# A change to a kernel

A Trainium2 kernel in Tile for eight cores. Each change is traced through the code before it is run; then its result is given, and at the end why.

## The inputs

From the reference program:

~~~python
D_MODEL = 1024
BATCH = 1
SEQ = 2048
DEPTH = 1
CTX_LEN = 256
GRID_W = 64
ROPE_THETA = 10000.0
Q_BLOCK = 128
LN_EPS = 1e-5
RMS_EPS = 1e-6
SUBLN_EPS = 1e-5
MLA_HEADS = 8
MLA_NOPE = 64
MLA_ROPE = 32
MLA_V = 64
MLA_Q_LORA = 384
MLA_KV_LORA = 256
MLA_WIDTH = MLA_HEADS * MLA_V
MLA_SCALE = (MLA_NOPE + MLA_ROPE) ** -0.5
DIFF_HEADS = 4
DIFF_HD = 64
DIFF_WIDTH = DIFF_HEADS * 2 * DIFF_HD
DIFF_SCALE = DIFF_HD ** -0.5
IN_SPLITS = (
    MLA_Q_LORA,
    MLA_KV_LORA,
    MLA_ROPE,
    MLA_WIDTH,
    DIFF_WIDTH,
    DIFF_WIDTH,
    DIFF_WIDTH,
    DIFF_WIDTH,
    2 * D_MODEL,
)
N_IN = sum(IN_SPLITS)
IN_OFFSETS = tuple(int(o) for o in np.cumsum(IN_SPLITS)[:-1])
ALPHA = (2 * DEPTH) ** 0.25
BETA = (8 * DEPTH) ** -0.25
kernel_name = "hybrid_mla_diffattn_dit_layer"
_drawn_inputs = setup_float32
def setup_float32(seed: int = 0) -> dict:
    key = jax.random.key(0)
    ks = jax.random.split(key, 20)
    nrm = lambda k, shape, s: jax.random.normal(k, shape, jnp.float32) * s
    L, D = DEPTH, D_MODEL
    return {
        "x": nrm(ks[0], (BATCH, SEQ, D), 1.0),
        "c": nrm(ks[1], (BATCH, D), 1.0),
        "ctx": nrm(ks[2], (BATCH, CTX_LEN, D), 1.0),
        "c_ctx": nrm(ks[3], (D,), 1.0),
        "w_mod": nrm(ks[4], (L, D, 3 * D), 0.5 * D ** -0.5),
        "b_mod": nrm(ks[5], (L, 3 * D), 0.01),
        "w_in": nrm(ks[6], (L, D, N_IN), D ** -0.5),
        "mla_q_norm": 1.0 + nrm(ks[7], (L, MLA_Q_LORA), 0.01),
        "mla_kv_norm": 1.0 + nrm(ks[8], (L, MLA_KV_LORA), 0.01),
        "w_uq": nrm(ks[9], (L, MLA_Q_LORA, MLA_HEADS * (MLA_NOPE + MLA_ROPE)), MLA_Q_LORA ** -0.5),
        "w_ukv": nrm(ks[10], (L, MLA_KV_LORA, MLA_HEADS * (MLA_NOPE + MLA_V)), MLA_KV_LORA ** -0.5),
        "diff_lambda": nrm(ks[11], (L, 4, DIFF_HD), 0.1),
        "diff_subln": 1.0 + nrm(ks[12], (L, 2 * DIFF_HD), 0.01),
        "w_oa": nrm(ks[13], (L, MLA_WIDTH, D), BETA * MLA_WIDTH ** -0.5),
        "w_ob": nrm(ks[14], (L, DIFF_WIDTH, D), BETA * DIFF_WIDTH ** -0.5),
        "w_out": nrm(ks[15], (L, D, D), BETA * D ** -0.5),
        "ln_g": 1.0 + nrm(ks[16], (L, D), 0.01),
        "ln_b": nrm(ks[17], (L, D), 0.01),
    }
def setup_float32(seed=0):
    import zlib
    import numpy as np
    out = dict(_drawn_inputs(seed))
    spreads = {}
    factors = {'ctx': 8.0,
     'c_ctx': 8.0,
     'b_mod': 8.0,
     'mla_q_norm': 8.0,
     'mla_kv_norm': 8.0,
     'w_uq': 8.0,
     'w_ukv': 6.794,
     'diff_lambda': 8.0,
     'diff_subln': 64.0,
     'w_oa': 6.748,
     'ln_g': 31.871,
     'ln_b': 32.84,
     'w_ob': 3.148}
    for name, (base, spread) in spreads.items():
        noise = np.random.default_rng([zlib.crc32(name.encode()), seed]).standard_normal(out[name].shape)
        drawn = base * np.exp(spread * noise) if base else spread * noise
        out[name] = __import__('jax').numpy.asarray(drawn.astype(out[name].dtype))
    for name, factor in factors.items():
        out[name] = (out[name] * factor).astype(out[name].dtype)
    return out
def setup_inputs():
    return {k: jnp.asarray(v).astype(jnp.bfloat16) for k, v in setup_float32(0).items()}
~~~

## The kernel

This version passes the check below. Parts that the changes do not touch are left out, as marked.

~~~python
import numpy as np
from contextlib import ExitStack
from concourse import mybir
import concourse.bass as bass
from concourse.kernels.custom_comms.mesh import tile_mesh_allgather_device, tile_mesh_alltoall_device
F32 = mybir.dt.float32
R32 = mybir.dt.float32r
BF = mybir.dt.bfloat16
ACT = mybir.ActivationFunctionType
ALU = mybir.AluOpType
AX = mybir.AxisListType
ALL = ("core_a", "core_b", "hbm")
GROUPS = [list(range(8))]
MLA_SCALE = 96.0 ** -0.5
DIFF_SCALE = 64.0 ** -0.5
ALPHA = 2.0 ** 0.25
def input_shard_spec():
    return {
        "x": (None, ALL, None),
        "w_mod": (None, None, ALL),
        "b_mod": (None, ALL),
    }
def _rope_rows(d_dim, half, tok):
    inv = 10000.0 ** (-np.arange(half, dtype=np.float64) / half)
    pos = [tok // 64, tok % 64]
    ang = np.zeros((d_dim, len(tok)))
    for d in range(d_dim):
        ang[d] = pos[d // (2 * half)] * inv[d % half]
    return np.cos(ang), np.sin(ang)
def _rope_perm(d_dim, half):
    p = np.zeros((d_dim, d_dim))
    for d in range(d_dim):
        if d % (2 * half) < half:
            p[d + half, d] = -1.0
        else:
            p[d - half, d] = 1.0
    return p
def kernel(tc, ins, outs):
# ... lines 39 to 43 left out
    for r in range(8):
# ... lines 45 to 47 left out
        td.append(np.tile(np.stack([cd, sd], 1)[:, :, None, :], (2, 1, 2, 1)))
        tq.append(np.tile(np.stack([cq_, sq_], 1), (4, 1, 1)))
# ... lines 50 to 57 left out
    E = mybir.EngineType
    with ExitStack() as st:
        per = st.enter_context(tc.sbuf_pool(name="per", bufs=1, side="left"))
        wgp = st.enter_context(tc.sbuf_pool(name="wgp", bufs=3, side="left"))
        wk = st.enter_context(tc.sbuf_pool(name="wk", bufs=2, side="left"))
        PE_ = tc.sbuf_pool(name="pe", bufs=1, side="right")
        pe = PE_.__enter__()
        WS = tc.sbuf_pool(name="wsm", bufs=3, side="right")
        wsm = WS.__enter__()
        PA = tc.sbuf_pool(name="pa", bufs=1, side="right")
        pa_ = PA.__enter__()
        PG = tc.psum_pool(name="psg0", bufs=8)
        psg0 = PG.__enter__()
        gen_pool = [psg0]
        st.enter_context(tc.manual_schedule(engines={E.PE, E.DVE, E.Activation, E.Pool, E.SP}))
        U = lambda f, *a: (lambda: f(*a))
        def gen(shape, dtype=F32, name="g"):
            return gen_pool[0].tile(shape, dtype, name=name, tag="g")
        def wtile(n, name="wg"):
            return wgp.tile([128, 8, n], BF, name=name, tag="wg")
        def stile(shape, name):
            return wsm.tile(shape, BF, name=name, tag="ws")
        def hold(t, src):
            nc.vector.tensor_copy(t, src)
        cin = per.tile([128, 2, 8], BF, name="cin")
        nc.sync.dma_start(out=cin[:, 0, :], in_=ins["c"][0].rearrange("(p k) -> p k", k=8))
        nc.sync.dma_start(out=cin[:, 1, :], in_=ins["c_ctx"].rearrange("(p k) -> p k", k=8))
        bm = per.tile([1, 384], BF, name="bm")
        nc.sync.dma_start(out=bm[:], in_=ins["b_mod"][0:1, :])
        wm = stile([128, 8, 384], "wm")
        nc.sync.dma_start(out=wm[:], in_=ins["w_mod"][0].rearrange("(p k) n -> p k n", k=8))
        xo = per.tile([128, 2, 1024], BF, name="xo")
        nc.sync.dma_start(out=xo[:], in_=ins["x"][0].rearrange("(i p) d -> p i d", p=128))
        cstb = per.tile([128, 3, 128], BF, name="cstb")
        nc.sync.dma_start(out=cstb[:], in_=cst_d[:, :, :])
        idb, prd = cstb[:, 0, :], cstb[:, 1, :]
        co = pa_.tile([128, 2, 1024], BF, name="co")
        nc.sync.dma_start(out=co[:], in_=ins["ctx"][0].rearrange("(i p) d -> p i d", p=128))
        QTd = per.tile([128, 2048], BF, name="QTd")
        KTd = per.tile([128, 2304], BF, name="KTd")
        Vd = per.tile([128, 18, 129], BF, name="Vd")
        QT = per.tile([97, 2048], R32, name="QT")
        KT = per.tile([97, 2304], R32, name="KT")
        Vm = per.tile([128, 18, 65], BF, name="Vm")
        onf = pe.tile([128, 256], F32, name="onf")
        nc.gpsimd.memset(onf[:], 1.0)
        one4 = per.tile([1, 2, 2], BF, name="one4")
        nc.vector.memset(one4[:], 0.0)
        nc.vector.memset(one4[:, :, 0:1], 1.0)
        onesb = per.tile([128, 128], BF, name="onesb")
        nc.vector.memset(onesb[:], 1.0)
        nc.vector.memset(Vd[:, 0:2, 128:129], 1.0)
        nc.vector.memset(Vm[:, 0:2, 64:65], 1.0)
        nc.vector.memset(QTd[64:128, :], 0.0)
        ones = pe.tile([128, 2], R32, name="ones")
        nc.vector.tensor_copy(ones[:], onf[:, 0:2])
        th = per.tile([128, 2, 8], F32, name="th")
        nc.scalar.activation(th[:], cin[:], ACT.Tanh, scale=0.5)
        s2 = per.tile([128, 2, 8], F32, name="s2")
        nc.vector.scalar_tensor_tensor(s2[:], th[:], 1.0, cin[:], op0=ALU.add, op1=ALU.mult)
        nc.vector.tensor_scalar(s2[:], s2[:], 0.5, None, op0=ALU.mult)
        sc = per.tile([128, 8, 2, 2], BF, name="sc")
        nc.vector.tensor_copy(sc[:, :, :, 0], s2[:].rearrange("p v k -> p k v"))
# ... lines 121 to 129 left out
        m6 = per.tile([128, 3, 2], F32, name="m6")
        nc.vector.tensor_reduce(m6[:], pm[:], axis=AX.X, op=ALU.add)
        mod8 = per.tile([128, 8, 6], F32, name="mod8")
# ... lines 133 to 136 left out
        qnb = pe.tile([128, 5], BF, name="qnb")
        wc1 = stile([128, 8, 288], "wc1")
        wc2 = stile([128, 8, 384], "wc2")
        tabd = pe.tile([128, 2, 2, 256], BF, name="tabd")
        tabq = pe.tile([128, 2, 256], F32, name="tabq")
        wdk, wdq, wdv = wtile(512, "wdk"), wtile(512, "wdq"), wtile(512, "wdv")
        wukv = stile([128, 2, 8, 128], "wukv")
        wukvR = pe.tile([128, 2, 1024], R32, name="wukvR")
        wuqR = pe.tile([128, 3, 768], R32, name="wuqR")
        wcr = pe.tile([128, 2, 128], R32, name="wcr")
# ... lines 147 to 160 left out
        idf = per.tile([128, 128], F32, name="idf")
        nc.vector.tensor_copy(idf[:], idb)
        prq = pe.tile([128, 128], R32, name="prq")
        nc.vector.tensor_copy(prq[:], cstb[:, 2, :])
        xT = pa_.tile([128, 2, 8, 128], BF, name="xT")
        cT = pa_.tile([128, 2, 8, 128], BF, name="cT")
# ... lines 167 to 176 left out
        mod = per.tile([128, 24, 2], F32, name="mod")
        nc.vector.tensor_copy(mod[:].rearrange("p b v -> p (b v)"), mod8[:].rearrange("p r s -> p (r s)"))
        nc.vector.tensor_scalar(mod[:, 8:16, :], mod[:, 8:16, :], 1.0, None, op0=ALU.add)
        wcR = pa_.tile([128, 8, 672], R32, name="wcR")
        hr = pa_.tile([128, 8, 512], R32, name="hr")
        hball = per.tile([128, 8, 512], BF, name="hball")
# ... lines 183 to 189 left out
        craw = pa_.tile([128, 2, 512], F32, name="craw")
# ... lines 191 to 197 left out
        for t in range(2):
            csq = wk.tile([128, 512], R32, name="csq", tag="w1")
# ... lines 200 to 202 left out
        kraw = pa_.tile([128, 256], R32, name="kraw")
# ... lines 204 to 208 left out
        qn = pe.tile([128, 5], F32, name="qn")
        nc.vector.tensor_copy(qn[:], qnb[:])
        cqR = pe.tile([128, 3, 256], R32, name="cqR")
        csqq = []
        for t in range(3):
# ... lines 214 to 216 left out
            csq = wk.tile([128, 256], R32, name="csq", tag=("w2", "w2", "w3")[t])
# ... lines 218 to 228 left out
        ka = pa_.tile([128, 256], F32, name="ka")
        kb = pa_.tile([128, 256], F32, name="kb")
        krs = pe.tile([128, 256], R32, name="krs")
        def rsqrt_steps(dst, src, n, eps, t):
# ... lines 233 to 241 left out
            for _ in range(3):
                steps.append(lambda: v.scalar_tensor_tensor(t[0], dst, -0.5, x, op0=ALU.mult, op1=ALU.mult))
                steps.append(lambda: v.tensor_tensor(t[0], t[0], dst, op=ALU.mult))
                steps.append(lambda: v.scalar_tensor_tensor(dst, t[0], 1.5, dst, op0=ALU.add, op1=ALU.mult))
            return steps
        def rsqrt(*a):
            for f in rsqrt_steps(*a):
                f()
        sK = pe.tile([64, 8, 256], BF, name="sK")
        sQ = pe.tile([64, 8, 256], BF, name="sQ")
        sV = pe.tile([128, 8, 2, 129], BF, name="sV")
        sMV = pe.tile([128, 8, 2, 65], BF, name="sMV")
        nc.gpsimd.memset(sV[:, :, :, 128:129], 1.0)
        nc.gpsimd.memset(sMV[:, :, :, 64:65], 1.0)
        def qk_mm(w, jj):
            pq_ = gen([128, 2, 256])
            for b in range(2):
                j = 2 * jj + b
                for k in range(8):
                    nc.tensor.matmul(pq_[:, b, :], w[:, k, j * 128:(j + 1) * 128], hball[:, k, 256:512], start=(k == 0), stop=(k == 7))
            qk = wk.tile([128, 2, 256], BF, name="qk", tag="w1")
            nc.scalar.copy(qk[:], pq_[:])
            return qk, jj
        def qk_rope(st_, dst, between=()):
            qk, jj = st_
# ... lines 267 to 269 left out
            t1 = wk.tile([128, 2, 256], BF, name="t1", tag="w2")
            nc.vector.tensor_tensor(t1[:], qk[:], tabd[:, 0], op=ALU.mult)
            between[0]()
            t2 = wk.tile([128, 2, 256], BF, name="t2", tag="w3")
# ... lines 274 to 282 left out
        rc6 = pe.tile([128, 3, 6], F32, name="rc6")
# ... lines 284 to 293 left out
        for i in range(6):
            dg = pa_.tile([128, 128], F32, name=f"dgr{i}")
            nc.vector.tensor_scalar(dg[:], idf[:], rc6[:, 2, i:i + 1], None, op0=ALU.mult)
            dgs.append(dg)
        def v_mm(t):
            pv = gen([128, 4, 128])
            for k in range(8):
                nc.tensor.matmul(pv[:].rearrange("p a b -> p (a b)"), hball[:, k, 256 + t * 128:384 + t * 128], wdv[:, k, :], start=(k == 0), stop=(k == 7))
            nc.scalar.copy(sV[:, 0::2, t, 0:128], pv[:])
            nc.scalar.copy(sV[:, 1::2, t, 0:128], pv[:])
# ... lines 304 to 330 left out
        ckv = pe.tile([128, 2, 512], R32, name="ckv")
        for t in range(2):
            nc.vector.scalar_tensor_tensor(ckv[:, t, :], craw[:, t, :], qn[:, 3 + t:4 + t], rkv[:], op0=ALU.mult, op1=ALU.mult)
        rq = pe.tile([128, 2, 256], F32, name="rq")
# ... lines 335 to 339 left out
        PS = tc.sbuf_pool(name="ps", bufs=1, side="right")
        ps_ = PS.__enter__()
        sMK = ps_.tile([64, 8, 256], R32, name="sMK")
        sMQ = ps_.tile([96, 8, 256], R32, name="sMQ")
        def exchange(pairs):
            with tc.collective(replica_groups=GROUPS, shared_outs=[o for o, _ in pairs], sems=len(pairs)) as cc:
                for (o, i), sem in zip(pairs, cc.sems):
                    if len(i.shape) == 3:
                        cc.remote_dma_broadcast_einops(o, i, remote_sem=sem, rearrange="R p S f -> S p R f")
                    else:
                        cc.remote_dma_broadcast_einops(o, i, remote_sem=sem, repeat="R p f -> S p R f")
                for (o, _), sem in zip(pairs, cc.sems):
                    cc.wait_inc(sem, 16, acquire=[o])
        exchange([(KTd[0:64, 256:2304].rearrange("d (r i) -> d r i", r=8), sK[:]),
                  (QTd[0:64, :].rearrange("d (r i) -> d r i", r=8), sQ[:]),
                  (Vd[:, 2:18, :].rearrange("p (r t) d -> p r (t d)", r=8), sV[:].rearrange("p h t d -> p h (t d)"))])
        for jj in range(2):
# ... lines 357 to 377 left out
        def mla_rope():
            pr_ = gen([128, 2, 256])
            for b in range(2):
                for k in range(3):
                    nc.tensor.matmul(pr_[:, b, :], wuqR[:, k, b * 128:(b + 1) * 128], cqR[:, k, :], start=(k == 0), stop=(k == 2))
            qs = ps_.tile([128, 2, 256], R32, name="qs")
            nc.vector.tensor_tensor(qs[:], pr_[:], rq[:], op=ALU.mult)
            ta = ps_.tile([128, 2, 256], F32, name="ta")
            for b in range(2):
                nc.gpsimd.tensor_tensor(ta[:, b, :], qs[:, b, :], tabq[:, 0, :], op=ALU.mult)
            fs["rope"] = qs, ta
        def mla_nope(jj):
            pn = gen([128, 2, 256])
            for b in range(2):
                j = 2 * jj + b
                for k in range(3):
                    nc.tensor.matmul(pn[:, b, :], wuqR[:, k, 256 + j * 128:384 + j * 128], cqR[:, k, :], start=(k == 0), stop=(k == 2))
            for o in range(2):
                nc.vector.tensor_tensor(sMQ[0:64, 4 * jj + o:4 * jj + o + 3:2, :], pn[64 * o:64 * o + 64], rq[64 * o:64 * o + 64], op=ALU.mult)
        def mla_rope_end():
            qs, ta = fs["rope"]
            prt = gen([128, 2, 256])
            nc.tensor.matmul(prt[:], prq[:], qs[:], start=True, stop=True)
            tb = ps_.tile([128, 2, 256], F32, name="tb")
            for b in range(2):
                nc.vector.tensor_tensor(tb[:, b, :], prt[:, b, :], tabq[:, 1, :], op=ALU.mult)
            for hh in range(4):
                nc.vector.tensor_tensor(sMQ[64:96, hh:hh + 5:4, :], ta[32 * hh:32 * hh + 32], tb[32 * hh:32 * hh + 32], op=ALU.add)
        fs = {}
# ... lines 407 to 415 left out
        scr = per.tile([1, 16], BF, name="scr")
        def after(i, src):
            nc.sync.dma_start(out=scr[0:1, i:i + 1], in_=src)
        def gate_load(b):
            base = (672, 2720, 3232, 3744, 4256, 4768)[b]
            wgs[b] = wtile(512)
            nc.sync.dma_start(out=wgs[b][:], in_=w_in[:, :, base:base + 512])
        after(0, sV[0:1, 7, 1, 0:1])
        gate_load(0)
        PS.__exit__(None, None, None)
        WS.__exit__(None, None, None)
        PE_.__exit__(None, None, None)
        PG.__exit__(None, None, None)
        p2 = st.enter_context(tc.sbuf_pool(name="p2", bufs=1, side="left"))
        pp = st.enter_context(tc.sbuf_pool(name="pp", bufs=3, side="left"))
        pst = st.enter_context(tc.psum_pool(name="pst", bufs=2))
        psa = st.enter_context(tc.psum_pool(name="psa", bufs=2))
        psg = st.enter_context(tc.psum_pool(name="psg", bufs=2))
        gen_pool[0] = psg
        gT = p2.tile([128, 8, 256], BF, name="gT")
        thT = p2.tile([128, 16, 256], BF, name="thT")
        def gate_unit(b, jj):
            box = {}
            def mm(i, k0):
                if "p" not in box:
                    box["p"] = gen([128, 2, 256])
                j = 2 * jj + i
                for k in range(k0, k0 + 4):
                    nc.tensor.matmul(box["p"][:, i, :], wgs[b][:, k, j * 128:(j + 1) * 128], hball[:, k, 256:512], start=(k == 0), stop=(k == 7))
            def end():
                pg, j0 = box["p"], b * 4 + 2 * jj
                if b < 2:
                    tg = wk.tile([128, 2, 256], F32, name="tg", tag="w2")
                    nc.scalar.activation(tg[:], pg[:], ACT.Tanh, scale=0.5)
                    nc.vector.scalar_tensor_tensor(gT[:, j0:j0 + 2, :], tg[:], 1.0, pg[:], op0=ALU.add, op1=ALU.mult)
                else:
                    nc.scalar.activation(thT[:, j0 - 8:j0 - 6, :], pg[:], ACT.Tanh, scale=0.5)
            def last():
                mm(1, 4)
                end()
            return [(0.5, U(mm, 0, 0)), (0.5, U(mm, 0, 4)), (0.5, U(mm, 1, 0)), (0.5, last)]
        fo = st.enter_context(tc.sbuf_pool(name="fo", bufs=1, side="right"))
        woab = fo.tile([128, 8, 1024], BF, name="woab")
        wout = fo.tile([128, 8, 1024], BF, name="wout")
        sub = per.tile([128, 1], F32, name="sub")
        subb = per.tile([128, 1], BF, name="subb")
        nc.sync.dma_start(out=subb[:], in_=ins["diff_subln"][0].rearrange("(p o) -> p o", o=1))
        lng = fo.tile([128, 1024], BF, name="lng")
        lnb = fo.tile([128, 1024], BF, name="lnb")
        nc.sync.dma_start(out=lng[:], in_=ins["ln_g"][0].partition_broadcast(128))
        nc.sync.dma_start(out=lnb[:], in_=ins["ln_b"][0].partition_broadcast(128))
        dl = fo.tile([128, 4, 64], BF, name="dl")
# ... lines 468 to 483 left out
        nlam = per.tile([128, 1], F32, name="nlam")
        gbc = fo.tile([128, 1024], BF, name="gbc")
        def prep_lam():
            nc.vector.tensor_scalar(sub[:], subb[:], 0.5 * (1.0 - (0.8 - 0.6)), None, op0=ALU.mult)
            lp = fo.tile([128, 2, 64], F32, name="lp")
            nc.vector.tensor_tensor(lp[:], dl[:, 0::2, :], dl[:, 1::2, :], op=ALU.mult)
            ls = fo.tile([128, 2], F32, name="ls")
            nc.vector.tensor_reduce(ls[:], lp[:], axis=AX.X, op=ALU.add)
            le = fo.tile([128, 2], F32, name="le")
            nc.scalar.activation(le[:], ls[:], ACT.Exp)
            nc.vector.tensor_tensor(nlam[:], le[:, 1:2], le[:, 0:1], op=ALU.subtract)
            nc.vector.tensor_scalar(nlam[:], nlam[:], -(0.8 - 0.6), None, op0=ALU.add)
        def prep_wob(k):
            nc.vector.tensor_scalar(woab[:, 4 + k, :], woab[:, 4 + k, :], sub[:], None, op0=ALU.mult)
        def prep_gate(h):
            pgb = gen([128, 4, 128])
            for j in range(4):
                dg = wk.tile([128, 128], BF, name="dg")
                nc.vector.tensor_scalar(dg[:], idb, mod[:, 16 + h * 4 + j, 0:1], 0.5, op0=ALU.mult, op1=ALU.mult)
                nc.tensor.matmul(pgb[:, j, :], onesb[:], dg[:], start=True, stop=True)
            nc.vector.tensor_copy(gbc[:, h * 512:(h + 1) * 512], pgb[:].rearrange("p a b -> p (a b)"))
        def prep_wout(k):
            nc.vector.tensor_tensor(wout[:, k, :], wout[:, k, :], gbc[:], op=ALU.mult)
        def chunk(Q, rows, c):
            return Q[0:rows, :].rearrange("d (r p i) -> d p r i", r=8, p=2)[:, c // 2, 4 * (c % 2):4 * (c % 2) + 4, :]
        HD = dict(i=0, Q=QTd, K=KTd, mr=64, sr=128, V=Vd, dv=128, scale=DIFF_SCALE)
        HM = dict(i=1, Q=QT, K=KT, mr=96, sr=97, V=Vm, dv=64, scale=MLA_SCALE)
        nmax = p2.tile([128, 2, 4, 4], F32, name="nmax")
        xmax = p2.tile([128, 2, 5], F32, name="xmax")
        rcp = p2.tile([128, 4], F32, name="rcp")
        def max_piece(H, c, qt, g):
            nm, mx = nmax[:, H["i"], c], xmax[:, qt % 2]
            q0 = (4 * (c % 2) + qt) * 256 + (c // 2) * 128
            n = 512 if g < 4 else 256
            pm_ = gen([128, 512])
            nc.tensor.matmul(pm_[:, 0:n], H["Q"][0:H["mr"], q0:q0 + 128], H["K"][0:H["mr"], g * 512:g * 512 + n], start=True, stop=True)
            nc.vector.tensor_reduce(mx[:, g:g + 1], pm_[:, 0:n], axis=AX.X, op=ALU.max)
            if g == 4:
                nc.vector.tensor_reduce(nm[:, qt:qt + 1], mx, axis=AX.X, op=ALU.max, negate=True)
        def max_full(H, c):
            return [(0.26 if g < 4 else 0.13, U(max_piece, H, c, qt, g)) for qt in range(4) for g in range(5)] + [(0.3, U(max_end, H, c))]
        def max_ctx(H, c, u):
            pm_ = gen([128, 2, 256])
            for i in range(2):
                q0 = (4 * (c % 2) + 2 * u + i) * 256 + (c // 2) * 128
                nc.tensor.matmul(pm_[:, i, :], H["Q"][0:H["mr"], q0:q0 + 128], H["K"][0:H["mr"], 0:256], start=True, stop=True)
            nc.vector.tensor_reduce(nmax[:, H["i"], c, 2 * u:2 * u + 2], pm_[:], axis=AX.X, op=ALU.max, negate=True)
        def max_end(H, c):
            nm = nmax[:, H["i"], c]
            ptm = gen([1, 4, 128])
            for qt in range(4):
                nc.tensor.transpose(ptm[:, qt, :], nm[:, qt:qt + 1], idf[:])
            r = H["mr"]
            nc.vector.tensor_copy(chunk(H["Q"], r + 1, c)[r:r + 1], ptm[:])
        oD = [p2.tile([128, 8, 128], BF, name=f"oD{p}") for p in range(2)]
        oM = [p2.tile([128, 8, 64], BF, name=f"oM{p}") for p in range(2)]
        rD = [p2.tile([128, 8, 128], BF, name=f"rD{p}") for p in range(2)]
        rM = [p2.tile([128, 8, 64], BF, name=f"rM{p}") for p in range(2)]
        def norm_d(p):
            od = fo.tile([128, 4, 128], F32, name="od")
            nc.vector.scalar_tensor_tensor(od[:], rD[p][:, 1::2, :], nlam[:], rD[p][:, 0::2, :], op0=ALU.mult, op1=ALU.add)
            sq = fo.tile([128, 4, 128], F32, name="sq")
            nc.vector.tensor_tensor(sq[:], od[:], od[:], op=ALU.mult)
            ms = fo.tile([128, 4], F32, name="ms")
            nc.vector.tensor_reduce(ms[:], sq[:], axis=AX.X, op=ALU.add)
            mt = fo.tile([128, 3, 4], F32, name="mt")
            rsqrt(mt[:, 2], ms[:], 128.0, 1e-5, (mt[:, 0], mt[:, 1]))
            odn = fo.tile([128, 4, 128], BF, name=f"odn{p}")
# ... lines 552 to 554 left out
        def trans(p, m):
            if m == 0:
                fs["oT", p] = fo.tile([128, 8, 128], BF, name=f"oT{p}")
            oT = fs["oT", p]
            ptt = gen([128, 4, 128], BF)
            lo = 4 - 4 * m
            for t in range(4):
                src = fs["odn", p][:, t, :] if m == 0 else rM[p][:, 2 * t:2 * t + 2, :].rearrange("p a b -> p (a b)")
                nc.tensor.transpose(ptt[:, t, :], src, idb)
            nc.vector.tensor_tensor(oT[:, lo:lo + 4, :], ptt[:], gT[:, lo:lo + 4, p * 128:(p + 1) * 128], op=ALU.mult)
        def branch(p, m, h):
            box = {}
            lo = 4 - 4 * m
            def mm(j):
                if j == 0:
                    box["p"] = gen([128, 4, 128])
                    if (m, h) == (0, 0):
                        fs["ub", p] = fo.tile([128, 8, 128], BF, name=f"ub{p}")
                        fs["uT", p] = fo.tile([128, 8, 128], BF, name=f"uT{p}")
                oT, pa = fs["oT", p], box["p"]
                dc = (h * 4 + j) * 128
                for k in range(4):
                    nc.tensor.matmul(pa[:, j, :], woab[:, lo + k, dc:dc + 128], oT[:, lo + k, :], start=(k == 0), stop=(k == 3))
                if j < 3:
                    return
                ub, uT = fs["ub", p], fs["uT", p]
                hs = slice(h * 4, h * 4 + 4)
                if m == 0:
                    nc.vector.scalar_tensor_tensor(ub[:, hs, :], thT[:, 8 + h * 4:12 + h * 4, p * 128:(p + 1) * 128], 1.0, pa[:], op0=ALU.add, op1=ALU.mult)
                else:
                    ua = fo.tile([128, 4, 128], BF, name="ua")
                    nc.vector.scalar_tensor_tensor(ua[:], thT[:, hs, p * 128:(p + 1) * 128], 1.0, pa[:], op0=ALU.add, op1=ALU.mult)
                    nc.vector.tensor_tensor(uT[:, hs, :], ua[:], ub[:, hs, :], op=ALU.add)
            return [(0.27, U(mm, j)) for j in range(4)]
        og = fo.tile([128, 8, 1024], BF, name="og")
        def zhalf(p, h):
            box = {}
            def mm(j0):
                if j0 == 0:
                    box["p"] = gen([128, 512])
                    if h == 0:
                        fs["z"] = fo.tile([128, 1024], F32, name="z")
                        fs["zs"] = fo.tile([128, 12], F32, name="zs")
                z, zs, uT, pz = fs["z"], fs["zs"], fs["uT", p], box["p"]
                for j in range(j0, j0 + 2):
                    nc.tensor.matmul(pz[:], uT[:, j, :], wout[:, j, h * 512:(h + 1) * 512], start=(j == 0), stop=(j == 7))
                if j0 < 6:
                    return
                zq = fo.tile([128, 512], BF, name="zq")
                hs = slice(h * 512, (h + 1) * 512)
                nc.vector.scalar_tensor_tensor(z[:, hs], xo[:, p, hs], ALPHA, pz[:], op0=ALU.mult, op1=ALU.add, accum_out=zs[:, h:h + 1])
                nc.scalar.activation(zq[:], z[:, hs], ACT.Square, accum_out=zs[:, 2 + h:3 + h])
            return [(0.53, U(mm, j0)) for j0 in (0, 2, 4, 6)]
        def lnorm(p):
            z, zs = fs["z"], fs["zs"]
            nc.vector.tensor_tensor(zs[:, 4:5], zs[:, 0:1], zs[:, 1:2], op=ALU.add)
            nc.vector.tensor_scalar(zs[:, 4:5], zs[:, 4:5], 1.0 / 1024, None, op0=ALU.mult)
            nc.vector.tensor_tensor(zs[:, 5:6], zs[:, 2:3], zs[:, 3:4], op=ALU.add)
            nc.vector.tensor_tensor(zs[:, 6:7], zs[:, 4:5], zs[:, 4:5], op=ALU.mult)
            nc.vector.scalar_tensor_tensor(zs[:, 7:8], zs[:, 5:6], 1.0 / 1024, zs[:, 6:7], op0=ALU.mult, op1=ALU.subtract)
            rsqrt(zs[:, 8:9], zs[:, 7:8], 1.0, 1e-5, (zs[:, 9:10], zs[:, 10:11]))
            zn = fo.tile([128, 1024], BF, name="zn")
            nc.vector.tensor_scalar(zn[:], z[:], zs[:, 4:5], zs[:, 8:9], op0=ALU.subtract, op1=ALU.mult)
            nc.vector.tensor_tensor(zn[:], zn[:], lng[:], op=ALU.mult)
            nc.vector.tensor_tensor(zn[:], zn[:], lnb[:], op=ALU.add)
            tile_mesh_allgather_device(tc, og[:], zn[:], "R p f -> S p R f", replica_groups=GROUPS)
            nc.sync.dma_start(out=out[0].rearrange("(r a i) d -> a i r d", r=8, a=2)[p], in_=og[:])
        chunks = [(HD, c) for c in range(4)] + [(HM, c) for c in range(4)]
        ptr = p2.tile([128, 2, 2, 128], BF, name="ptr")
        okf = p2.tile([128, 4, 4], BF, name="okf")
        groups = [(n, g) for n in range(8) for g in range(9)]
        pts = {}
        pos = {}
        def scores(H, c, g):
            ps = pst.tile([128, 2, 4, 128], F32, name="ps")
            for j in range(2):
                kt = 2 * g + j
                nc.tensor.matmul(ps[:, j], H["K"][0:H["sr"], kt * 128:(kt + 1) * 128], chunk(H["Q"], H["sr"], c), start=True, stop=True)
            pt = pp.tile([128, 2, 4, 128], BF, name="pt")
            nc.scalar.activation(pt[:], ps[:], ACT.Exp, scale=H["scale"])
            return pt
        def accumulate(H, po, pt, g, j):
            per_bank = 4 // len(po)
            kt = 2 * g + j
            for qt in range(4):
                nc.tensor.matmul(po[qt // per_bank][:, qt % per_bank, :], pt[:, j, qt, :], H["V"][:, kt, :],
                                 start=(kt == 0 and qt % per_bank == 0), stop=(kt == 17), skip_group_check=True)
        def finish(H, c, po, qts=range(4), rc=None):
            dv, per_bank = H["dv"], len(qts) // len(po)
            rc = wk.tile([128, 4], F32, name="rc") if rc is None else rc
            for bk in range(len(po)):
                nc.vector.reciprocal(rc[:, bk * per_bank:(bk + 1) * per_bank], po[bk][:, :, dv])
            for i, qt in enumerate(qts):
                o = po[i // per_bank][:, i % per_bank, 0:dv]
                r = 4 * (c % 2) + qt
                if dv == 128:
                    nc.vector.tensor_scalar(oD[c // 2][:, r, :], o, rc[:, i:i + 1], None, op0=ALU.mult)
                else:
                    nc.vector.tensor_scalar(oM[c // 2][:, r, :], o, rc[:, i:i + 1], 0.5, op0=ALU.mult, op1=ALU.mult)
        def s_group(i):
            n, g = groups[i]
            H, c = chunks[n]
            pts[i] = scores(H, c, g)
        def pv_group(i, j):
            n, g = groups[i]
            H, c = chunks[n]
            if g == 0 and j == 0:
                nb = 1 if H["dv"] == 64 else 2
                pos[n] = [psa.tile([128, 4 // nb, H["dv"] + 1], F32, name="po") for _ in range(nb)]
            po = pos[n]
            accumulate(H, po, pts[i], g, j)
            if g == 8 and j == 1:
                finish(H, c, po)
                if n < 4:
                    per_bank = 4 // len(po)
                    for bk in range(len(po)):
                        nc.vector.tensor_scalar(okf[:, n, bk * per_bank:(bk + 1) * per_bank], po[bk][:, :, H["dv"]], 1e30, None, op0=ALU.is_lt)
        flg = {}
        def flag(lo, hi):
            w = (hi - lo) * 4
            pf = gen([1, w])
            nc.tensor.matmul(pf[:], onesb[:, 0:1], okf[:, lo:hi, :].rearrange("p a b -> p (a b)"), start=True, stop=True)
            fs_ = p2.tile([1, 2], F32, name=f"fs{lo}")
            nc.vector.tensor_reduce(fs_[:, 0:1], pf[:], axis=AX.X, op=ALU.add)
            fi = p2.tile([1, 1], mybir.dt.int32, name=f"fi{lo}")
            nc.vector.tensor_scalar(fi[:], fs_[:, 0:1], 128.0 * w - 0.5, None, op0=ALU.is_lt)
            flg[lo] = fi
        def redo(lo, hi):
            v = nc.values_load(flg[lo][0:1, 0:1], min_val=0, max_val=1)
            with tc.If(v > 0):
                for n in range(lo, hi):
# ... lines 686 to 688 left out
                    for hq in range(2):
                        po = gen([128, 2, H["dv"] + 1])
                        for g in range(9):
                            ps = gen([128, 2, 2, 128])
                            for j in range(2):
                                kt = 2 * g + j
                                nc.tensor.matmul(ps[:, j], H["K"][0:H["sr"], kt * 128:(kt + 1) * 128], chunk(H["Q"], H["sr"], c)[:, 2 * hq:2 * hq + 2, :], start=True, stop=True)
                            nc.scalar.activation(ptr[:], ps[:], ACT.Exp, scale=H["scale"])
                            for j in range(2):
                                for i in range(2):
                                    nc.tensor.matmul(po[:, i, :], ptr[:, j, i, :], H["V"][:, 2 * g + j, :],
                                                     start=(g + j + i == 0), stop=(g == 8 and j == 1), skip_group_check=True)
                        finish(H, c, [po], (2 * hq, 2 * hq + 1), rcp)
        def send(o, r):
            tile_mesh_alltoall_device(tc, r[:], o[:], replica_groups=GROUPS)
        def run(pieces):
            for _, f in pieces:
                f()
        def spread_over(pieces, lo, hi, slots):
            total = sum(c for c, _ in pieces) + 1e-9
            at = 0.0
            for c, f in pieces:
                slots[min(hi - 1, lo + int((hi - lo) * at / total))].append(f)
                at += c
        whole = lambda pieces: (sum(c for c, _ in pieces), U(run, pieces))
        Z = lambda f, *a: [(0.0, U(f, *a))]
        S3 = 27
        slots = [[[] for _ in range(S3)] for _ in range(8)]
        every = [slots[n][q] for n in range(8) for q in range(S3)]
        for n in range(3):
            H, c = chunks[n + 1]
            spread_over([(0.3, U(max_ctx, H, c, 0)), (0.3, U(max_ctx, H, c, 1)), (0.3, U(max_end, H, c))], 12, 22, slots[n])
        spread_over([p for c in range(4) for p in max_full(HM, c)], 14, 4 * S3 - 2, every)
        spread_over([whole(gate_unit(b, jj)) for b in range(6) for jj in range(2)], 6, 4 * S3, every)
        spread_over([(1, prep_lam)] + [(1, U(prep_wob, k)) for k in range(4)], 2, 20, slots[4])
        spread_over(Z(flag, 0, 4), 3, 4, slots[4])
        spread_over(Z(redo, 0, 4) + Z(send, oD[0], rD[0]) + Z(send, oD[1], rD[1]), 9, 10, slots[4])
        spread_over([(1, U(prep_gate, 0)), (1, U(prep_gate, 1))] + [(1, U(prep_wout, k)) for k in range(8)], 0, S3, slots[4])
        spread_over(Z(norm_d, 0), 20, 21, slots[4])
        spread_over(Z(norm_d, 1), 3, 4, slots[5])
        spread_over([(0.3, U(trans, 0, 0)), whole(branch(0, 0, 0)), whole(branch(0, 0, 1)), (0.3, U(trans, 1, 0)), whole(branch(1, 0, 0)), whole(branch(1, 0, 1))], 3, S3, slots[5])
        spread_over(Z(send, oM[0], rM[0]), 0, 1, slots[6])
        spread_over([(0.3, U(trans, 0, 1)), whole(branch(0, 1, 0)), whole(branch(0, 1, 1)), whole(zhalf(0, 0)), whole(zhalf(0, 1))] + Z(lnorm, 0), 12, S3, slots[6])
        max_ctx(HD, 0, 0)
        max_ctx(HD, 0, 1)
        max_end(HD, 0)
        s_group(0)
        for i, (n, g) in enumerate(groups):
            if i + 1 < len(groups):
                s_group(i + 1)
            for q in range(3):
                for f in slots[n][3 * g + q]:
                    f()
                if q < 2:
                    pv_group(i, q)
        send(oM[1], rM[1])
        trans(1, 1)
        for h in range(2):
            run(branch(1, 1, h))
        for h in range(2):
            run(zhalf(1, h))
        lnorm(1)
~~~

## The check

Each version is built for the chip and then run in the instruction-level simulator with its race detector on. The run must end, and the outputs must be finite and agree with the reference within bounds. A version can fail by a data race, a semaphore race, a deadlock, NaN or inf, wrong values, a read of memory that it has not written, or a refusal by the build. The simulator fills memory that was never written with NaN and refuses most reads of bytes that still belong to an earlier tile. Tile gives a tile its slot at its first write; tiles of one tag take their slots in the order in which the code first writes them, while other ready work may be reordered; a deadlock over slots is found when the kernel is built.

## Change 1, to the kernel above

~~~diff
--- before.py
+++ after.py
@@ -73,6 +73,8 @@
         U = lambda f, *a: (lambda: f(*a))
         def gen(shape, dtype=F32, name="g"):
             return gen_pool[0].tile(shape, dtype, name=name, tag="g")
+        def aux(shape, dtype=F32, name="x"):
+            return psx.tile(shape, dtype, name=name, tag="x")
         def wtile(n, name="wg"):
             return wgp.tile([128, 8, n], BF, name=name, tag="wg")
         def stile(shape, name):
@@ -107,7 +109,7 @@
         onesb = per.tile([128, 128], BF, name="onesb")
         nc.vector.memset(onesb[:], 1.0)
         nc.vector.memset(Vd[:, 0:2, 128:129], 1.0)
-        nc.vector.memset(Vm[:, 0:2, 64:65], 1.0)
+        nc.vector.memset(Vm[:, 0:2, 64:65], 2.0)
         nc.vector.memset(QTd[64:128, :], 0.0)
         ones = pe.tile([128, 2], R32, name="ones")
         nc.vector.tensor_copy(ones[:], onf[:, 0:2])
@@ -252,7 +254,7 @@
         sV = pe.tile([128, 8, 2, 129], BF, name="sV")
         sMV = pe.tile([128, 8, 2, 65], BF, name="sMV")
         nc.gpsimd.memset(sV[:, :, :, 128:129], 1.0)
-        nc.gpsimd.memset(sMV[:, :, :, 64:65], 1.0)
+        nc.gpsimd.memset(sMV[:, :, :, 64:65], 2.0)
         def qk_mm(w, jj):
             pq_ = gen([128, 2, 256])
             for b in range(2):
@@ -427,8 +429,9 @@
         PE_.__exit__(None, None, None)
         PG.__exit__(None, None, None)
         p2 = st.enter_context(tc.sbuf_pool(name="p2", bufs=1, side="left"))
-        pp = st.enter_context(tc.sbuf_pool(name="pp", bufs=3, side="left"))
-        pst = st.enter_context(tc.psum_pool(name="pst", bufs=2))
+        pp = st.enter_context(tc.sbuf_pool(name="pp", bufs=4, side="left"))
+        pst = st.enter_context(tc.psum_pool(name="pst", bufs=3))
+        psx = st.enter_context(tc.psum_pool(name="psx", bufs=1))
         psa = st.enter_context(tc.psum_pool(name="psa", bufs=2))
         psg = st.enter_context(tc.psum_pool(name="psg", bufs=2))
         gen_pool[0] = psg
@@ -438,7 +441,7 @@
             box = {}
             def mm(i, k0):
                 if "p" not in box:
-                    box["p"] = gen([128, 2, 256])
+                    box["p"] = aux([128, 2, 256])
                 j = 2 * jj + i
                 for k in range(k0, k0 + 4):
                     nc.tensor.matmul(box["p"][:, i, :], wgs[b][:, k, j * 128:(j + 1) * 128], hball[:, k, 256:512], start=(k == 0), stop=(k == 7))
@@ -494,23 +497,23 @@
             nc.vector.tensor_tensor(nlam[:], le[:, 1:2], le[:, 0:1], op=ALU.subtract)
             nc.vector.tensor_scalar(nlam[:], nlam[:], -(0.8 - 0.6), None, op0=ALU.add)
         def prep_wob(k):
-            nc.vector.tensor_scalar(woab[:, 4 + k, :], woab[:, 4 + k, :], sub[:], None, op0=ALU.mult)
+            nc.gpsimd.tensor_scalar(woab[:, 4 + k, :], woab[:, 4 + k, :], sub[:], None, op0=ALU.mult)
         def prep_gate(h):
-            pgb = gen([128, 4, 128])
+            pgb = aux([128, 4, 128])
             for j in range(4):
                 dg = wk.tile([128, 128], BF, name="dg")
-                nc.vector.tensor_scalar(dg[:], idb, mod[:, 16 + h * 4 + j, 0:1], 0.5, op0=ALU.mult, op1=ALU.mult)
+                nc.vector.tensor_scalar(dg[:], idb, mod[:, 16 + h * 4 + j, 0:1], 0.5 / ALPHA, op0=ALU.mult, op1=ALU.mult)
                 nc.tensor.matmul(pgb[:, j, :], onesb[:], dg[:], start=True, stop=True)
             nc.vector.tensor_copy(gbc[:, h * 512:(h + 1) * 512], pgb[:].rearrange("p a b -> p (a b)"))
         def prep_wout(k):
-            nc.vector.tensor_tensor(wout[:, k, :], wout[:, k, :], gbc[:], op=ALU.mult)
+            nc.gpsimd.tensor_tensor(wout[:, k, :], wout[:, k, :], gbc[:], op=ALU.mult)
         def chunk(Q, rows, c):
             return Q[0:rows, :].rearrange("d (r p i) -> d p r i", r=8, p=2)[:, c // 2, 4 * (c % 2):4 * (c % 2) + 4, :]
         HD = dict(i=0, Q=QTd, K=KTd, mr=64, sr=128, V=Vd, dv=128, scale=DIFF_SCALE)
         HM = dict(i=1, Q=QT, K=KT, mr=96, sr=97, V=Vm, dv=64, scale=MLA_SCALE)
         nmax = p2.tile([128, 2, 4, 4], F32, name="nmax")
         xmax = p2.tile([128, 2, 5], F32, name="xmax")
-        rcp = p2.tile([128, 4], F32, name="rcp")
+        rcp = p2.tile([128, 4, 1], F32, name="rcp")
         def max_piece(H, c, qt, g):
             nm, mx = nmax[:, H["i"], c], xmax[:, qt % 2]
             q0 = (4 * (c % 2) + qt) * 256 + (c // 2) * 128
@@ -586,84 +589,84 @@
                     nc.vector.scalar_tensor_tensor(ua[:], thT[:, hs, p * 128:(p + 1) * 128], 1.0, pa[:], op0=ALU.add, op1=ALU.mult)
                     nc.vector.tensor_tensor(uT[:, hs, :], ua[:], ub[:, hs, :], op=ALU.add)
             return [(0.27, U(mm, j)) for j in range(4)]
-        og = fo.tile([128, 8, 1024], BF, name="og")
+        og = fo.tile([128, 2, 8, 512], BF, name="og")
+        st6 = fo.tile([128, 2, 6], F32, name="st6")
+        mv = fo.tile([128, 6], F32, name="mv")
+        epst = fo.tile([128, 1], F32, name="epst")
+        nc.gpsimd.memset(epst[:], 1e-5 / ALPHA ** 2)
+        def zx(p, h):
+            fs["z", h] = gen([128, 512]) if p == 0 else pst.tile([128, 512], F32, name="ps")
+            nc.tensor.matmul(fs["z", h][:], idb, xo[:, p, h * 512:(h + 1) * 512], start=True, stop=False)
         def zhalf(p, h):
-            box = {}
-            def mm(j0):
-                if j0 == 0:
-                    box["p"] = gen([128, 512])
-                    if h == 0:
-                        fs["z"] = fo.tile([128, 1024], F32, name="z")
-                        fs["zs"] = fo.tile([128, 12], F32, name="zs")
-                z, zs, uT, pz = fs["z"], fs["zs"], fs["uT", p], box["p"]
-                for j in range(j0, j0 + 2):
-                    nc.tensor.matmul(pz[:], uT[:, j, :], wout[:, j, h * 512:(h + 1) * 512], start=(j == 0), stop=(j == 7))
-                if j0 < 6:
-                    return
-                zq = fo.tile([128, 512], BF, name="zq")
+            pz = fs["z", h]
+            for j in range(8):
+                nc.tensor.matmul(pz[:], fs["uT", p][:, j, :], wout[:, j, h * 512:(h + 1) * 512], start=False, stop=(j == 7))
+            nc.vector.bn_stats(out=st6[:, h, :], in_=pz[:])
+        def lnorm(p, fast):
+            nc.vector.bn_aggr(out=mv[:, 0:2], in_=st6[:])
+            if fast:
+                nc.scalar.activation(mv[:, 2:3], mv[:, 1:2], ACT.Sqrt, bias=epst[:])
+            else:
+                rsqrt(mv[:, 3:4], mv[:, 1:2], 1.0, 1e-5 / ALPHA ** 2, (mv[:, 4:5], mv[:, 5:6]))
+            t, zn = [], []
+            for h in range(2):
+                t.append(fo.tile([128, 512], F32, name=f"zt{h}"))
+                zn.append(fo.tile([128, 512], BF, name=f"zn{h}"))
                 hs = slice(h * 512, (h + 1) * 512)
-                nc.vector.scalar_tensor_tensor(z[:, hs], xo[:, p, hs], ALPHA, pz[:], op0=ALU.mult, op1=ALU.add, accum_out=zs[:, h:h + 1])
-                nc.scalar.activation(zq[:], z[:, hs], ACT.Square, accum_out=zs[:, 2 + h:3 + h])
-            return [(0.53, U(mm, j0)) for j0 in (0, 2, 4, 6)]
-        def lnorm(p):
-            z, zs = fs["z"], fs["zs"]
-            nc.vector.tensor_tensor(zs[:, 4:5], zs[:, 0:1], zs[:, 1:2], op=ALU.add)
-            nc.vector.tensor_scalar(zs[:, 4:5], zs[:, 4:5], 1.0 / 1024, None, op0=ALU.mult)
-            nc.vector.tensor_tensor(zs[:, 5:6], zs[:, 2:3], zs[:, 3:4], op=ALU.add)
-            nc.vector.tensor_tensor(zs[:, 6:7], zs[:, 4:5], zs[:, 4:5], op=ALU.mult)
-            nc.vector.scalar_tensor_tensor(zs[:, 7:8], zs[:, 5:6], 1.0 / 1024, zs[:, 6:7], op0=ALU.mult, op1=ALU.subtract)
-            rsqrt(zs[:, 8:9], zs[:, 7:8], 1.0, 1e-5, (zs[:, 9:10], zs[:, 10:11]))
-            zn = fo.tile([128, 1024], BF, name="zn")
-            nc.vector.tensor_scalar(zn[:], z[:], zs[:, 4:5], zs[:, 8:9], op0=ALU.subtract, op1=ALU.mult)
-            nc.vector.tensor_tensor(zn[:], zn[:], lng[:], op=ALU.mult)
-            nc.vector.tensor_tensor(zn[:], zn[:], lnb[:], op=ALU.add)
-            tile_mesh_allgather_device(tc, og[:], zn[:], "R p f -> S p R f", replica_groups=GROUPS)
-            nc.sync.dma_start(out=out[0].rearrange("(r a i) d -> a i r d", r=8, a=2)[p], in_=og[:])
+                nc.vector.scalar_tensor_tensor(t[h][:], fs["z", h][:], mv[:, 0:1], lng[:, hs], op0=ALU.subtract, op1=ALU.mult)
+                if fast and h == 0:
+                    nc.vector.reciprocal(mv[:, 3:4], mv[:, 2:3])
+            nc.vector.scalar_tensor_tensor(zn[0][:], t[0][:], mv[:, 3:4], lnb[:, 0:512], op0=ALU.mult, op1=ALU.add)
+            t2 = fo.tile([128, 512], BF, name="zt2")
+            nc.scalar.activation(t2[:], t[1][:], ACT.Copy, scale=mv[:, 3:4])
+            nc.vector.tensor_tensor(zn[1][:], t2[:], lnb[:, 512:1024], op=ALU.add)
+            o4 = out[0].rearrange("(r a i) d -> a i r d", r=8, a=2)[p]
+            with tc.collective(replica_groups=GROUPS, shared_outs=[og[:, h] for h in range(2)], sems=2) as cc:
+                for h in range(2):
+                    cc.remote_dma_broadcast_einops(og[:, h], zn[h][:], remote_sem=cc.sems[h], repeat="R p f -> S p R f")
+                for h in range(2):
+                    cc.wait_inc(cc.sems[h], 16, acquire=[og[:, h]])
+            for h in range(2):
+                nc.sync.dma_start(out=o4[:, :, h * 512:(h + 1) * 512], in_=og[:, h])
         chunks = [(HD, c) for c in range(4)] + [(HM, c) for c in range(4)]
         ptr = p2.tile([128, 2, 2, 128], BF, name="ptr")
         okf = p2.tile([128, 4, 4], BF, name="okf")
-        groups = [(n, g) for n in range(8) for g in range(9)]
+        steps_ = [(n, kt) for n in range(8) for kt in range(18)]
         pts = {}
         pos = {}
-        def scores(H, c, g):
-            ps = pst.tile([128, 2, 4, 128], F32, name="ps")
-            for j in range(2):
-                kt = 2 * g + j
-                nc.tensor.matmul(ps[:, j], H["K"][0:H["sr"], kt * 128:(kt + 1) * 128], chunk(H["Q"], H["sr"], c), start=True, stop=True)
-            pt = pp.tile([128, 2, 4, 128], BF, name="pt")
+        def scores(H, c, kt):
+            ps = pst.tile([128, 4, 128], F32, name="ps")
+            nc.tensor.matmul(ps[:], H["K"][0:H["sr"], kt * 128:(kt + 1) * 128], chunk(H["Q"], H["sr"], c), start=True, stop=True)
+            pt = pp.tile([128, 4, 128], BF, name="pt")
             nc.scalar.activation(pt[:], ps[:], ACT.Exp, scale=H["scale"])
             return pt
-        def accumulate(H, po, pt, g, j):
+        def accumulate(H, po, pt, kt):
             per_bank = 4 // len(po)
-            kt = 2 * g + j
             for qt in range(4):
-                nc.tensor.matmul(po[qt // per_bank][:, qt % per_bank, :], pt[:, j, qt, :], H["V"][:, kt, :],
+                nc.tensor.matmul(po[qt // per_bank][:, qt % per_bank, :], pt[:, qt, :], H["V"][:, kt, :],
                                  start=(kt == 0 and qt % per_bank == 0), stop=(kt == 17), skip_group_check=True)
-        def finish(H, c, po, qts=range(4), rc=None):
-            dv, per_bank = H["dv"], len(qts) // len(po)
-            rc = wk.tile([128, 4], F32, name="rc") if rc is None else rc
+        def finish(H, c, po, q0=0, rc=None):
+            dv, n = H["dv"], po[0].shape[1]
+            rc = wk.tile([128, 4, 1], F32, name="rc") if rc is None else rc
+            o = (oD if dv == 128 else oM)[c // 2]
             for bk in range(len(po)):
-                nc.vector.reciprocal(rc[:, bk * per_bank:(bk + 1) * per_bank], po[bk][:, :, dv])
-            for i, qt in enumerate(qts):
-                o = po[i // per_bank][:, i % per_bank, 0:dv]
-                r = 4 * (c % 2) + qt
-                if dv == 128:
-                    nc.vector.tensor_scalar(oD[c // 2][:, r, :], o, rc[:, i:i + 1], None, op0=ALU.mult)
-                else:
-                    nc.vector.tensor_scalar(oM[c // 2][:, r, :], o, rc[:, i:i + 1], 0.5, op0=ALU.mult, op1=ALU.mult)
-        def s_group(i):
-            n, g = groups[i]
+                nc.vector.reciprocal(rc[:, bk * n:(bk + 1) * n, :], po[bk][:, :, dv:dv + 1])
+            for bk in range(len(po)):
+                r = 4 * (c % 2) + q0 + bk * n
+                nc.vector.tensor_tensor(o[:, r:r + n, :], po[bk][:, :, 0:dv], rc[:, bk * n:(bk + 1) * n, :].to_broadcast([128, n, dv]), op=ALU.mult)
+        def s_kt(i):
+            n, kt = steps_[i]
             H, c = chunks[n]
-            pts[i] = scores(H, c, g)
-        def pv_group(i, j):
-            n, g = groups[i]
+            pts[i] = scores(H, c, kt)
+        def pv_kt(i):
+            n, kt = steps_[i]
             H, c = chunks[n]
-            if g == 0 and j == 0:
+            if kt == 0:
                 nb = 1 if H["dv"] == 64 else 2
                 pos[n] = [psa.tile([128, 4 // nb, H["dv"] + 1], F32, name="po") for _ in range(nb)]
             po = pos[n]
-            accumulate(H, po, pts[i], g, j)
-            if g == 8 and j == 1:
+            accumulate(H, po, pts.pop(i), kt)
+            if kt == 17:
                 finish(H, c, po)
                 if n < 4:
                     per_bank = 4 // len(po)
@@ -698,9 +701,7 @@
                                 for i in range(2):
                                     nc.tensor.matmul(po[:, i, :], ptr[:, j, i, :], H["V"][:, 2 * g + j, :],
                                                      start=(g + j + i == 0), stop=(g == 8 and j == 1), skip_group_check=True)
-                        finish(H, c, [po], (2 * hq, 2 * hq + 1), rcp)
-        def send(o, r):
-            tile_mesh_alltoall_device(tc, r[:], o[:], replica_groups=GROUPS)
+                        finish(H, c, [po], 2 * hq, rcp)
         def run(pieces):
             for _, f in pieces:
                 f()
@@ -712,39 +713,42 @@
                 at += c
         whole = lambda pieces: (sum(c for c, _ in pieces), U(run, pieces))
         Z = lambda f, *a: [(0.0, U(f, *a))]
-        S3 = 27
+        S3 = 18
         slots = [[[] for _ in range(S3)] for _ in range(8)]
         every = [slots[n][q] for n in range(8) for q in range(S3)]
         for n in range(3):
             H, c = chunks[n + 1]
-            spread_over([(0.3, U(max_ctx, H, c, 0)), (0.3, U(max_ctx, H, c, 1)), (0.3, U(max_end, H, c))], 12, 22, slots[n])
-        spread_over([p for c in range(4) for p in max_full(HM, c)], 14, 4 * S3 - 2, every)
-        spread_over([whole(gate_unit(b, jj)) for b in range(6) for jj in range(2)], 6, 4 * S3, every)
-        spread_over([(1, prep_lam)] + [(1, U(prep_wob, k)) for k in range(4)], 2, 20, slots[4])
-        spread_over(Z(flag, 0, 4), 3, 4, slots[4])
-        spread_over(Z(redo, 0, 4) + Z(send, oD[0], rD[0]) + Z(send, oD[1], rD[1]), 9, 10, slots[4])
-        spread_over([(1, U(prep_gate, 0)), (1, U(prep_gate, 1))] + [(1, U(prep_wout, k)) for k in range(8)], 0, S3, slots[4])
-        spread_over(Z(norm_d, 0), 20, 21, slots[4])
-        spread_over(Z(norm_d, 1), 3, 4, slots[5])
-        spread_over([(0.3, U(trans, 0, 0)), whole(branch(0, 0, 0)), whole(branch(0, 0, 1)), (0.3, U(trans, 1, 0)), whole(branch(1, 0, 0)), whole(branch(1, 0, 1))], 3, S3, slots[5])
-        spread_over(Z(send, oM[0], rM[0]), 0, 1, slots[6])
-        spread_over([(0.3, U(trans, 0, 1)), whole(branch(0, 1, 0)), whole(branch(0, 1, 1)), whole(zhalf(0, 0)), whole(zhalf(0, 1))] + Z(lnorm, 0), 12, S3, slots[6])
+            spread_over([(0.3, U(max_ctx, H, c, 0)), (0.3, U(max_ctx, H, c, 1)), (0.3, U(max_end, H, c))], 9, 15, slots[n])
+        spread_over([p for c in range(4) for p in max_full(HM, c)], 6, 4 * S3 - 1, every)
+        spread_over([whole(gate_unit(b, jj)) for b in range(6) for jj in range(2)], 3, 4 * S3, every)
+        spread_over([(1, prep_lam)] + [(1, U(prep_wob, k)) for k in range(4)], 0, 6, slots[3])
+        spread_over([(1, U(prep_gate, 0)), (1, U(prep_gate, 1))] + [(1, U(prep_wout, k)) for k in range(8)], 6, S3, slots[3])
+        spread_over(Z(flag, 0, 4), 2, 3, slots[4])
+        spread_over(Z(redo, 0, 4) + Z(exchange, [(rD[p][:], oD[p][:]) for p in range(2)]), 6, 7, slots[4])
+        spread_over(Z(norm_d, 0), 17, 18, slots[4])
+        spread_over(Z(norm_d, 1), 4, 5, slots[5])
+        spread_over([(0.3, U(trans, 0, 0)), whole(branch(0, 0, 0)), whole(branch(0, 0, 1)), (0.3, U(trans, 1, 0)), whole(branch(1, 0, 0)), whole(branch(1, 0, 1))], 5, S3, slots[5])
+        spread_over(Z(exchange, [(rM[0][:], oM[0][:])]), 0, 1, slots[6])
+        spread_over([(0.3, U(trans, 0, 1)), whole(branch(0, 1, 0)), whole(branch(0, 1, 1)), (0.3, U(zx, 0, 0)), (0.3, U(zx, 0, 1)), (2.1, U(zhalf, 0, 0)), (2.1, U(zhalf, 0, 1))], 4, S3, slots[6])
+        spread_over(Z(lnorm, 0, False), 0, 1, slots[7])
         max_ctx(HD, 0, 0)
         max_ctx(HD, 0, 1)
         max_end(HD, 0)
-        s_group(0)
-        for i, (n, g) in enumerate(groups):
-            if i + 1 < len(groups):
-                s_group(i + 1)
-            for q in range(3):
-                for f in slots[n][3 * g + q]:
-                    f()
-                if q < 2:
-                    pv_group(i, q)
-        send(oM[1], rM[1])
+        s_kt(0)
+        s_kt(1)
+        for i, (n, kt) in enumerate(steps_):
+            if i + 2 < len(steps_):
+                s_kt(i + 2)
+            for f in slots[n][kt]:
+                f()
+            pv_kt(i)
+        nc.scalar.activation(mv[:, 5:6], epst[:], ACT.Sqrt)
+        exchange([(rM[1][:], oM[1][:])])
+        for h in range(2):
+            zx(1, h)
         trans(1, 1)
         for h in range(2):
             run(branch(1, 1, h))
         for h in range(2):
-            run(zhalf(1, h))
-        lnorm(1)
+            zhalf(1, h)
+        lnorm(1, True)
~~~

### Trace

**1. The diff by hunk.**
- `aux`: new allocator, pool `psx`, tag "x".
- The denominator columns of `Vm` and `sMV` become 2.0.
- `pp` goes 3 to 4; `pst` 2 to 3; `psx` has one buffer.
- `gate_unit` and `prep_gate` use `aux`; the gate scale becomes `0.5 / ALPHA`.
- `prep_wob` and `prep_wout` move to GpSimd; `rcp` becomes `[128, 4, 1]`.
- `og` becomes `[128, 2, 8, 512]`; new `st6`, `mv`, `epst`.
- `zx` puts x into PSUM through `idb`; `zhalf` accumulates; `lnorm` uses bn statistics and a two-semaphore collective.
- Scores go one key tile at a time, two ahead; `finish` broadcasts.
- `send` becomes `exchange`; the slot table is 8 x 18; the tail changes.

**2. PSUM count.** `ps` is `[128, 4, 128]` F32, 2048 bytes, one bank. `pst` 3 + `psx` 1 + `psa` 2 + `psg` 2 = 8 banks, exactly the eight that the Trainium skill gives on its PSUM page. `psx` is opened before any call of `aux`, since its first call comes from the slot loop.

**3. Does the lookahead exhaust slots?** At i=0, scores 0 and 1 exist and `s_kt(2)` comes before `pv_kt(0)`: three live `pt`, with four slots. At i=70, scores 70, 71, 72 are live. At i=143 only 143 remains. A `ps` is free after its Exp, so score i+3 waits only on the Exp of i, which waits on nothing later. No cycle.

**4. Does a chunk's query row get its maximum before its scores?** Scores (n+1, 0) are issued at i=(n,16), before `slots[n][16]`. The `max_ctx` pieces have lo=9, hi=15, total 0.9: slots 9, 11 and 13 (12 if rounding goes down). 13 < 16, so `max_end` precedes. For MLA each chunk costs 4*(1.04+0.13)+0.3 = 4.98, total 19.92. The first `max_end` is at 6+int(65*4.68/19.92)=21, the last at 6+int(65*19.62/19.92)=70, which is `slots[3][16]`. It serves n=7. Chunk 4's scores start at (3,16), long after index 21. Row 96 is written in time.

**5. `psx` with one slot.** Gate units are `whole`, so one unit allocates, does 16 matmuls and its readers in one call. `prep_gate` likewise runs to its copy. No two "x" tiles need to live at once, even where both land in `slots[3]`.

**6. Do the z tiles starve `psg`?** In slots[6] the total is 0.3+1.08+1.08+0.3+0.3+2.1+2.1 = 7.26 over 14 slots from 4: trans at 4, branches at 4 and 6, `zx` at 8 and 9, `zhalf` at 9 and 13. From slot 9 both "g" slots are held until `lnorm(0)` in `slots[7][0]`. Other users of `gen`: max pieces end in n=3, flag and redo are in n=4, the loop's branches come earlier, `trans(1, 1)` and `branch(1, 1, h)` come after the loop. None falls between. For p=1, `zx` takes two of three `pst` slots after the last score. Closed.

**7. Accumulation bits.** `zx` has start=True into its own bank; `zhalf` has start=False for j 0..7, stop at 7. The Trainium skill's PSUM page says `first_mm` clears only the bank it writes, so the matmuls between, all in other banks, cannot clear these bits. The sum is x plus the branch.

**8. Is the normalisation the same?** Old z = ALPHA*x + u*wout*g/2. New z = x + u*wout*g/(2 ALPHA), which is old z / ALPHA. Variance shrinks by ALPHA squared, and eps is `1e-5 / ALPHA ** 2` on both paths. `idb.T @ xo[:, p]` gives tokens on partitions, 512 columns. `bn_stats` writes six values per half and `bn_aggr` takes both halves; `mv[:, 0:2]` is mean and variance. Equal halves make this the 1024-wide figure.

**9. Who writes `mv[:, 3:4]` before it is read?** Slow path: `rsqrt` has it as dst; the first lines of `rsqrt_steps` are left out, its printed loop ends in dst. Fast path: Sqrt to column 2, reciprocal to column 3 after the first subtraction, before `zn[0]` and the ACT Copy. The preload Sqrt writes column 5 after `lnorm(0)`, and nobody reads it afterwards. `epst` is memset before. Tile orders the cross-engine pairs.

**10. Are the operands legal?** `t[h]` reads one PSUM tensor plus SBUF `lng`; `finish` reads one PSUM `po` plus SBUF `rc`. That keeps the limit of one PSUM tensor input. GpSimd touches `woab`, `wout`, `gbc`, `sub`, `epst`: all SBUF. Sqrt takes a `[128,1]` bias and Copy a `[128,1]` scale, which the ScalarE page describes as pointer operands. GpSimd's in-place `wout` product reads `gbc` after both `prep_gate` calls: list order puts them first, in slots 6 and 7.

**11. `finish` shapes.** Diff: two `po` of `[128,2,129]`, n=2; rc `[128,2,1]` broadcast to `[128,2,128]`; r = 4*(c%2) + 0 and + 2. MLA: one `[128,4,65]`, n=4. Redo: n=2, q0 0 or 2, `rcp[:, 0:2, :]`. All eight rows are written. Where did MLA's 0.5 go? Both printed denominator writers, context and sent, hold 2.0, so 1/(2s) supplies it. The MLA exchange of `sMV` is in left-out lines; redo covers only n 0..3, so it needs no MLA factor.

**12. Exchanges.** `oD` is complete after (3,17); flag at [4][2], redo then exchange at [4][6], in list order. `norm_d` is at [4][17] and [5][4]; trans starts at [5][5]. `oM[0]` is complete after (5,17), sent at [6][0]; trans at [6][4]. `oM[1]` is sent after the loop. Shapes `[128,8,128]` and `[128,8,64]` take the three-axis branch used for `sK`.

**13. `og` used twice.** Could p=1 data land while p=0 is being stored? `og[:, h]` is named in `shared_outs` and acquired by its own semaphore before the store is traced, so the store is a recorded reader ahead of the second collective. `og[:, h]` is `[128,8,512]`, `zn[h]` `[128,512]`, matching the repeat pattern; each wait is on its own semaphore, for 16 as in `exchange`.

**14. Earlier weight preparation and space.** `prep_lam` now runs in n=3; its loads are in partly left-out lines before the loop, so program order still precedes. `pp` falls from 6 to 4 KiB; the `fo` temporaries stay near 7 KiB.

**15. Weighing.** No fault was found. The riskiest new access is the pair of z tiles holding both `psg` slots; `spread_over(Z(lnorm, 0, False), 0, 1, slots[7])` closes it by draining them before any later `gen`. Remaining doubt lies in the ACT Copy with a tensor scale and the collective over slices of `og`. The forecast is a pass.

Verdict before the run: it passes the check (chance of passing: 83 in 100).

### Result

The version passed the check.

## Why change 1 passed

A near version deadlocked:

~~~text
concourse.bass_interp.DeadlockException: Deadlock detected!
Tile g_3461 (needed by I-3462, InstMatmult from kernel.py::566) is waiting for a slot of tag 'g' (without tag= or offset=, a tile's tag is its name) of pool 'psg' (bufs=2); all of that tag's slots are held by g_3449, g_3451.
If the tiles on a line above must be live at the same time, raise bufs= for their tag or give some of them another tag.
Core 0, ins I-3463, InstMatmult from kernel.py::566 deadlocked waiting for instruction I-3462, InstMatmult from kernel.py::566 to start in instruction I-3463
[cut]
~~~

From that version to this one:

~~~diff
--- before.py
+++ after.py
@@ -596,5 +596,5 @@
         nc.gpsimd.memset(epst[:], 1e-5 / ALPHA ** 2)
         def zx(p, h):
-            fs["z", h] = gen([128, 512])
+            fs["z", h] = gen([128, 512]) if p == 0 else pst.tile([128, 512], F32, name="ps")
             nc.tensor.matmul(fs["z", h][:], idb, xo[:, p, h * 512:(h + 1) * 512], start=True, stop=False)
         def zhalf(p, h):
@@ -730,5 +730,5 @@
         spread_over([(0.3, U(trans, 0, 0)), whole(branch(0, 0, 0)), whole(branch(0, 0, 1)), (0.3, U(trans, 1, 0)), whole(branch(1, 0, 0)), whole(branch(1, 0, 1))], 5, S3, slots[5])
         spread_over(Z(exchange, [(rM[0][:], oM[0][:])]), 0, 1, slots[6])
-        spread_over([(0.5, U(zx, 0, 0)), (0.5, U(zx, 0, 1)), (0.3, U(trans, 0, 1)), whole(branch(0, 1, 0)), whole(branch(0, 1, 1)), (2.1, U(zhalf, 0, 0)), (2.1, U(zhalf, 0, 1))], 4, S3, slots[6])
+        spread_over([(0.3, U(trans, 0, 1)), whole(branch(0, 1, 0)), whole(branch(0, 1, 1)), (0.3, U(zx, 0, 0)), (0.3, U(zx, 0, 1)), (2.1, U(zhalf, 0, 0)), (2.1, U(zhalf, 0, 1))], 4, S3, slots[6])
         spread_over(Z(lnorm, 0, False), 0, 1, slots[7])
         max_ctx(HD, 0, 0)
~~~

The riskiest place is pool `psg`: two slots of tag "g", shared by the long-lived z tiles and every short `gen` user. A z tile from `zx(0, h)` is read last in `lnorm(0, False)`. That read needs `zhalf`, which needs `uT`, which `branch(0, 1, h)` finishes from `oT`, whose MLA half `trans(0, 1)` writes. `trans` and `branch` take "g" slots themselves.

In this version the list in `slots[6]` puts `trans` and both branches before the two `zx` pieces. They land at 4, 4, 6, 8 and 9, so the z tiles fill both slots only once the others are done. In the tail, `zx(1, h)` precedes `trans(1, 1)`, but `pst.tile([128, 512], F32, name="ps")` takes those tiles out of `psg`.

The near version had the `zx` pieces first (both at 4, `trans` at 5) and no `pst` branch. Its message says `g_3461` waits for a slot of tag 'g' in `psg`, all held by `g_3449, g_3451`. The message gives no Python names, but by the diffs' line numbers line 566 is `nc.tensor.transpose(ptt[:, t, :], src, idb)` in `trans`, so `g_3461` is a `ptt`. The first `trans` after a pair of z tiles is `trans(0, 1)`, and the two "g" tiles before it in code order, the holders, are those of `zx(0, 0)` and `zx(0, 1)`. Tiles get slots in the code's order, so this is a cycle found at build. Its tail has the same cycle; whether it fails there alone is not run. The rule comes from the message and the code.

On a chip. No chip run of this version is shown, and a pass in the simulator leaves that open.

The trace in hindsight. Step 6 decided it: it places `trans` and the branches before `zx` and sends p=1 to `pst`. Step 15 names the `lnorm` line as the closer; that line drains the z tiles, but the order in `slots[6]` and the `pst` branch are what avoid the near version's cycle.

Step 4 is false at "slots 9, 11 and 13 (12 if rounding goes down)". The `1e-9` in `total` pulls both quotients just below 2 and 4, so the slots are 9, 10 and 12; the conclusion stands.

Step 13 rests on how the builder orders remote writes to `og`, and steps 9, 11 and 14 partly on left-out lines. The pass settles in the simulator the two doubts of step 15, the scaled Copy and the collective over `og` slices.

To carry over. When a change keeps PSUM tiles open from an early first matmul to a late reader and they hold all of their tag's slots, check that everything producing the late inputs either takes its slots of that tag earlier in code order or uses another tag or pool.
